# A change to a kernel

A Trainium2 kernel in Tile. Each change is traced through the code before it is run; then its result is given, and at the end why.

## The reference

~~~python
import jax, jax.numpy as jnp
from jax import lax
import numpy as np
D_MODEL = 1024
BATCH = 1
SEQ = 1024
DEPTH = 1
D_MIX = D_MODEL
D_A = D_MIX // 2
D_B = D_MIX - D_A
HEADS_A = 4
HEAD_DIM_A = D_A // HEADS_A
HEADS_B = 8
CHUNK = 128
CONV_B_WIDTH = 31
D_FF = 2816
CONV_F_WIDTH = 3
D_IN = 2 * D_A + 2 * D_B
LN_EPS = 1e-5
DEEPNORM_ALPHA = (2.0 * DEPTH) ** 0.25
DEEPNORM_BETA = (8.0 * DEPTH) ** -0.25
kernel_name = "hybrid_sgu_conformer_convffn_deepnorm"
def _layernorm(x, g, b):
    xf = x.astype(jnp.float32)
    mu = jnp.mean(xf, axis=-1, keepdims=True)
    var = jnp.mean(jnp.square(xf - mu), axis=-1, keepdims=True)
    y = (xf - mu) * lax.rsqrt(var + LN_EPS)
    return (y * g.astype(jnp.float32) + b.astype(jnp.float32)).astype(x.dtype)
def _causal_depthwise_conv(x, w, b):
    k = w.shape[0]
    y = lax.conv_general_dilated(
        x, w[:, None, :].astype(x.dtype), window_strides=(1,),
        padding=[(k - 1, 0)], dimension_numbers=("NWC", "WIO", "NWC"),
        feature_group_count=x.shape[-1])
    return y + b
def setup_inputs(seed: int = 0) -> dict:
    key = jax.random.key(seed)
    ks = jax.random.split(key, 24)
    f32 = jnp.float32
    nrm = lambda k, shape, s: jax.random.normal(k, shape, f32) * s
    gain = lambda k, shape: 1.0 + nrm(k, shape, 0.02)
    return {
        "x": jax.random.normal(ks[0], (BATCH, SEQ, D_MODEL), f32),
        "w_in": nrm(ks[1], (D_MODEL, D_IN), D_MODEL ** -0.5),
        "b_in": nrm(ks[2], (D_IN,), 0.02),
        "ln_a_g": gain(ks[3], (HEADS_A, HEAD_DIM_A)),
        "ln_a_b": nrm(ks[4], (HEADS_A, HEAD_DIM_A), 0.02),
        "w_spatial": nrm(ks[5], (HEADS_A, CHUNK, CHUNK), CHUNK ** -0.5),
        "b_spatial": gain(ks[6], (HEADS_A, CHUNK)),
        "conv_b_w": nrm(ks[7], (CONV_B_WIDTH, D_B), CONV_B_WIDTH ** -0.5),
        "conv_b_b": nrm(ks[8], (D_B,), 0.02),
        "ln_b_g": gain(ks[9], (D_B,)),
        "ln_b_b": nrm(ks[10], (D_B,), 0.02),
        "w_out": nrm(ks[11], (D_MIX, D_MODEL), D_MIX ** -0.5 * DEEPNORM_BETA),
        "b_out": nrm(ks[12], (D_MODEL,), 0.02),
        "ln1_g": gain(ks[13], (D_MODEL,)),
        "ln1_b": nrm(ks[14], (D_MODEL,), 0.02),
        "w_up": nrm(ks[15], (D_MODEL, 2 * D_FF), D_MODEL ** -0.5),
        "conv_f_w": nrm(ks[16], (CONV_F_WIDTH, 2 * D_FF), CONV_F_WIDTH ** -0.5),
        "conv_f_b": nrm(ks[17], (2 * D_FF,), 0.02),
        "w_down": nrm(ks[18], (D_FF, D_MODEL), D_FF ** -0.5 * DEEPNORM_BETA),
        "ln2_g": gain(ks[19], (D_MODEL,)),
        "ln2_b": nrm(ks[20], (D_MODEL,), 0.02),
    }
def _token_mixing(x, w_in, b_in, ln_a_g, ln_a_b, w_spatial, b_spatial,
                  conv_b_w, conv_b_b, ln_b_g, ln_b_b, w_out, b_out):
    bsz, seq, _ = x.shape
    n_chunks = seq // CHUNK
    h = x @ w_in + b_in
    za, zb = h[..., :2 * D_A], h[..., 2 * D_A:]
    za = jax.nn.gelu(za, approximate=False)
    u, v = za[..., :D_A], za[..., D_A:]
    v = _layernorm(v.reshape(bsz, seq, HEADS_A, HEAD_DIM_A), ln_a_g, ln_a_b)
    v = v.reshape(bsz, n_chunks, CHUNK, HEADS_A, HEAD_DIM_A)
    causal = jnp.tril(jnp.ones((CHUNK, CHUNK), dtype=w_spatial.dtype))
    ws = w_spatial * causal
    sv = jnp.einsum("hts,bcshd->bcthd", ws, v) + b_spatial.T[None, None, :, :, None]
    y_a = u * sv.reshape(bsz, seq, D_A)
    a_b, g_b = zb[..., :D_B], zb[..., D_B:]
    yb = a_b * jax.nn.sigmoid(g_b)
    yb = _causal_depthwise_conv(yb, conv_b_w, conv_b_b)
    y_b = jax.nn.silu(_layernorm(yb, ln_b_g, ln_b_b))
    y = jnp.concatenate([y_a, y_b], axis=-1)
    return y @ w_out + b_out
def _conv_ffn(x, w_up, conv_f_w, conv_f_b, w_down):
    h = _causal_depthwise_conv(x @ w_up, conv_f_w, conv_f_b)
    gate, val = h[..., :D_FF], h[..., D_FF:]
    return (jax.nn.silu(gate) * val) @ w_down
def reference(x, w_in, b_in, ln_a_g, ln_a_b, w_spatial, b_spatial, conv_b_w, conv_b_b,
              ln_b_g, ln_b_b, w_out, b_out, ln1_g, ln1_b, w_up, conv_f_w, conv_f_b,
              w_down, ln2_g, ln2_b):
    for _ in range(DEPTH):
        mix = _token_mixing(x, w_in, b_in, ln_a_g, ln_a_b, w_spatial, b_spatial,
                            conv_b_w, conv_b_b, ln_b_g, ln_b_b, w_out, b_out)
        x = _layernorm(DEEPNORM_ALPHA * x + mix, ln1_g, ln1_b)
        ffn = _conv_ffn(x, w_up, conv_f_w, conv_f_b, w_down)
        x = _layernorm(DEEPNORM_ALPHA * x + ffn, ln2_g, ln2_b)
    return x
_first_inputs = setup_inputs
def setup_inputs(seed=0):
    import zlib
    import numpy as np
    out = dict(_first_inputs(seed))
    spreads = {}
    factors = {'b_in': 6.759,
     'ln_a_g': 8.0,
     'ln_a_b': 8.0,
     'b_spatial': 8.0,
     'conv_b_b': 7.041,
     'ln_b_g': 8.0,
     'ln_b_b': 8.0,
     'b_out': 3.441,
     'ln1_b': 2.753,
     'conv_f_b': 7.042,
     'ln2_g': 2.835,
     'ln2_b': 2.95}
    for name, (base, spread) in spreads.items():
        noise = np.random.default_rng([zlib.crc32(name.encode()), seed]).standard_normal(out[name].shape)
        drawn = base * np.exp(spread * noise) if base else spread * noise
        out[name] = __import__('jax').numpy.asarray(drawn.astype(out[name].dtype))
    for name, factor in factors.items():
        out[name] = (out[name] * factor).astype(out[name].dtype)
    return out
_narrow_inputs = setup_inputs
def setup_inputs(seed=0):
    out = dict(_narrow_inputs(seed))
    wider = {'ln_a_g': 8.09,
     'ln_a_b': 8.6,
     'b_spatial': 5.33,
     'ln_b_g': 4.86,
     'ln_b_b': 4.64,
     'b_out': 3.39,
     'ln2_g': 3.15,
     'ln2_b': 3.19}
    for name, times in wider.items():
        mean = out[name].mean()
        out[name] = (mean + times * (out[name] - mean)).astype(out[name].dtype)
    return out
_drawn_inputs = setup_inputs
def setup_inputs(seed=0):
    import zlib
    import numpy as np
    out = dict(_drawn_inputs(seed))
    spreads = {}
    factors = {}
    for name, (base, spread) in spreads.items():
        noise = np.random.default_rng([zlib.crc32(name.encode()), seed]).standard_normal(out[name].shape)
        drawn = base * np.exp(spread * noise) if base else spread * noise
        out[name] = __import__('jax').numpy.asarray(drawn.astype(out[name].dtype))
    for name, factor in factors.items():
        out[name] = (out[name] * factor).astype(out[name].dtype)
    return out
~~~

## The kernel

This version passes the check below. Parts that the changes do not touch are left out, as marked.

~~~python
import numpy as np
import concourse.bacc as bacc
import concourse.bass as bass
import concourse.tile as tile
from concourse import mybir
from concourse.bass_utils import run_bass_kernel_spmd
from concourse.masks import make_identity
F32 = mybir.dt.float32
F32R = mybir.dt.float32r
AF = mybir.ActivationFunctionType
ALU = mybir.AluOpType
PSUM = bass.MemoryType.PSUM
P = 128
D = 1024
S = 1024
KT = D // P
NF = 22
KW = 31
PAD = KW - 1
EPS = 1e-5
ALPHA = 2.0 ** 0.25
GROUP = 2
NOFF = 8
PRIO = 400
FILL = 16
C_BIN = 0
C_LAG = C_BIN + 16
C_LAB = C_LAG + 4
C_CBW = C_LAB + 4
C_CBB = C_CBW + 4 * KW
C_LBG = C_CBB + 4
C_LBB = C_LBG + 4
C_CFW = C_LBB + 4
C_CFB = C_CFW + 2 * NF * 3
C_END = C_CFB + 2 * NF
def build(tc, xT, x, w_in, w_out, w_up, w_down, cvec, wsT, rows, bsp, out):
    nc = tc.nc
    ts = lambda i, n: slice(i * n, (i + 1) * n)
    with tc.tile_pool(name="const", bufs=1) as cp, tc.tile_pool(name="w", bufs=1) as wp, tc.tile_pool(
        name="a", bufs=16
    ) as ap_, tc.tile_pool(name="xr", bufs=8) as xp, tc.tile_pool(name="r", bufs=3) as rp, tc.tile_pool(
        name="st", bufs=3
    ) as stp, tc.tile_pool(name="mm", bufs=2, space=PSUM) as mmp:
        cv = cp.tile([P, C_END], F32, name="cv")
        ident = cp.tile([P, P], F32, name="ident")
        def col(i):
            return cv[:, i : i + 1]
        def A(dt, name, shape=(P, 1024)):
            return ap_.tile(list(shape), dt, tag="A", name=name)
        def load(src, name, pool=None, tag="raw", eng=None):
            t = (pool or wp).tile([P, 1024], F32, tag=tag, name=name, **({"bufs": 3} if tag == "raw" else {}))
            nc.sync.dma_start(t, src)
            return t
        last_pool = [None]
        def split(raw, hi, lo, hi_eng, lo_eng):
            if hi_eng is nc.scalar:
                nc.scalar.copy(hi, raw)
            else:
                hi_eng.tensor_copy(hi, raw)
            lo_eng.tensor_tensor(out=lo, in0=raw, in1=hi.bitcast(F32), op=ALU.subtract)
            if lo_eng is nc.gpsimd:
                last_pool[0] = nc.cur_bb.bb.instructions[-1]
        def wsplit(raw, name, lo_eng=None):
            hi = wp.tile([P, 1024], F32R, tag="whi", name=f"{name}h", bufs=2)
            lo = wp.tile([P, 1024], F32R, tag="wlo", name=f"{name}l", bufs=2)
            split(raw, hi, lo, nc.scalar, lo_eng or nc.gpsimd)
            return hi, lo
        epst = cp.tile([P, 1], F32, name="epst")
        def rstd_row(mv, name, shift):
            ve = stp.tile([P, 4], F32, tag="row", name=f"row{name}", bufs=4)
            hv, sd, y, t = (ve[:, i : i + 1] for i in range(4))
            v = nc.vector
            nc.scalar.activation(sd, mv[:, 1:2], AF.Sqrt, bias=epst)
            v.tensor_scalar(out=hv, in0=mv[:, 1:2], scalar1=-0.5, scalar2=-0.5 * EPS, op0=ALU.mult, op1=ALU.add)
            v.reciprocal(y, sd)
            v.scalar_tensor_tensor(out=t, in0=y, scalar=hv, in1=y, op0=ALU.mult, op1=ALU.mult)
            v.scalar_tensor_tensor(out=y, in0=t, scalar=1.5, in1=y, op0=ALU.add, op1=ALU.mult)
            if not shift:
                return y, None
            v.scalar_tensor_tensor(out=sd, in0=mv[:, 0:1], scalar=-1.0, in1=y, op0=ALU.mult, op1=ALU.mult)
            return y, sd
        def rstd(var, mu, n, name):
            hv, y, t, nb = (
                stp.tile([P, n], F32, tag=f"{q}{n}", name=f"{q}{name}", bufs=2) for q in ("hv", "y", "t", "nb")
# ... lines 85 to 94 left out
        with tc.tile_pool(name="b", bufs=16) as bp, tc.tile_pool(name="ps", bufs=2, space=PSUM) as psp:
            def misc(name, shape=(P, 512)):
                return psp.tile(list(shape), F32, tag="misc", name=name)
# ... lines 98 to 100 left out
            warm = wp.tile([P, 1024], F32, tag="raw", name="warm", bufs=3)
            warmr = wp.tile([P, 1024], F32R, tag="whi", name="warmr", bufs=2)
            nc.vector.memset(warm[:, 0:512], 0.0)
            nc.vector.tensor_copy(warmr[:, 0:512], warm[:, 0:512])
            wps = psp.tile([P, 512], F32, tag="cacc", name="warmps")
            for _ in range(6):
                nc.tensor.matmul(wps, warmr[:, 0:P], warmr[:, 0:512], start=True, stop=True)
            def raw_w(i):
                w_raw[i] = wp.tile([P, 1024], F32, tag="raw", name=f"wr{i}", bufs=3)
                w_hl[i] = (
                    wp.tile([P, 1024], F32R, tag="whi", name=f"w{i}h", bufs=2),
                    wp.tile([P, 1024], F32R, tag="wlo", name=f"w{i}l", bufs=2),
                )
            def part_w(i, a, b, eng):
                nc.sync.dma_start(w_raw[i][:, a:b], w_in[order[i]][:, a:b])
                split(w_raw[i][:, a:b], w_hl[i][0][:, a:b], w_hl[i][1][:, a:b], nc.scalar, eng)
            def part_x(k, a, b):
                if a == 0:
                    xraw[k] = A(F32, f"xraw{k}")
                    xhi[k] = bp.tile([P, 1024], F32R, tag="B", name=f"xhi{k}")
                    xlo[k] = bp.tile([P, 1024], F32R, tag="B", name=f"xlo{k}")
                nc.sync.dma_start(xraw[k][:, a:b], xT[k][:, a:b])
                split(xraw[k][:, a:b], xhi[k][:, a:b], xlo[k][:, a:b], nc.scalar, nc.vector)
# ... lines 124 to 139 left out
            for j in range(4):
                t = xp.tile([P, PAD + S], F32, tag="x", name=f"ybin{j}")
                nc.gpsimd.memset(t[:, 0:PAD], 0.0)
                ybin.append(t)
            wraw = rp.tile([P, 2, 4, P], F32, tag="R", name="wsraw")
            whl = rp.tile([P, 2, 4, P], F32R, tag="R", name="wshl")
            ones = cp.tile([P, P], F32, name="ones")
            onesr = cp.tile([P, P], F32R, name="onesr")
# ... lines 148 to 166 left out
            def mm_steps(ps, w, ks, rhs_hi, rhs_lo, halves=(0, 1)):
                hi, lo = w
                for k in ks:
                    for wt, xt, first in ((hi, rhs_hi, True), (hi, rhs_lo, False), (lo, rhs_hi, False)):
                        for hf in halves:
                            nc.tensor.matmul(
                                ps[hf] if isinstance(ps, list) else ps[:, ts(hf, 512)], wt[:, ts(k, P)], xt(k, hf),
                                start=first and k == 0, stop=(not first) and wt is lo and k == KT - 1,
                            )
# ... lines 176 to 178 left out
            def conv_part(j, hf):
                xin, off = ybin[j], hf * 512
                n = next(i for i, p in enumerate(pairs) if (j, hf) in p)
                if n not in ptile:
                    ptile[n] = [
                        xp.tile([P, 1054], F32, tag="x", name=f"part{n}_{i}")[:, 0:1024].rearrange(
# ... lines 185 to 191 left out
                for k in range(1, 1 + NOFF):
# ... lines 193 to 197 left out
                    t = tb[:, k % 2]
                    nc.scalar.activation(t, src, AF.Copy, scale=w)
                    nc.gpsimd.tensor_tensor(out=part, in0=part, in1=t, op=ALU.add)
                parts[j, hf] = part
            def conv(j, hf):
                xin, off = ybin[j], hf * 512
                acc = psp.tile([P, 512], F32, tag="cacc", name=f"acc{j}_{hf}")
                w = lambda k: col(C_CBW + j * KW + k)
                xs = lambda k: xin[:, off + k : off + k + 512]
                first = parts.get((j, hf))
                if first is None:
                    nc.scalar.activation(acc, xs(KW - 1), AF.Identity, bias=col(C_CBB + j), scale=w(KW - 1))
                    taps = list(range(KW - 2, -1, -1))
                    first = acc
                else:
                    taps = list(range(KW - 1, NOFF, -1)) + [0]
                for n, k in enumerate(taps):
                    nc.vector.scalar_tensor_tensor(
                        out=xs(0) if k == 0 else acc, in0=xs(k), scalar=w(k), in1=first if n == 0 else acc,
                        op0=ALU.mult, op1=ALU.add,
                    )
                    yield
            pairs = [((0, 0), (0, 1)), ((1, 0), (2, 0)), ((3, 0), (1, 1)), ((2, 1), (3, 1))]
            avail = -1
            def conv_queue():
                for n, (a, b) in enumerate(pairs):
                    while max(a[0], b[0]) > avail:
                        yield False
                    ga, gb = conv(*a), conv(*b)
                    live = [ga, gb]
                    while live:
                        for g in list(live):
                            try:
                                next(g)
                                yield True
                            except StopIteration:
                                live.remove(g)
                    done.append(a)
                    done.append(b)
            done = []
            queue = conv_queue()
            def fill(n):
                for _ in range(n):
                    if not next(queue, False):
                        break
            yb_hl = {}
            def ln_b(hf):
                xn = []
                for c in range(2):
                    if hf == 0:
                        xn.append(A(F32, f"xn{hf}_{c}", (P, 2, 512)))
                    else:
                        xn.append(wp.tile([P, 2, 512], F32, tag=("whi", "wlo")[c], name=f"xn{hf}_{c}", bufs=2))
                xn = [xn[c // 2][:, c % 2] for c in range(4)]
                st = stp.tile([P, 4, 6], F32, tag="bst", name=f"bst{hf}")
                mv = stp.tile([P, 4, 2], F32, tag="bmv", name=f"bmv{hf}")
                for c in range(4):
                    tp = misc(f"tb{hf}_{c}")
                    for j in range(4):
                        nc.tensor.transpose(tp[:, ts(j, P)], ybin[j][:, hf * 512 + c * P : hf * 512 + (c + 1) * P], ident)
                    nc.scalar.copy(xn[c], tp)
                    nc.vector.bn_stats(st[:, c], tp)
                for c in range(4):
                    nc.vector.bn_aggr(mv[:, c], st[:, c])
                yield
                r, nb = rstd(mv[:, :, 1], mv[:, :, 0], 4, f"b{hf}")
                for c in range(4):
                    nc.scalar.activation(xn[c], xn[c], AF.Identity, bias=nb[:, c : c + 1], scale=r[:, c : c + 1])
                yield
                hi = [A(F32R, f"ybh{hf}_{i}", (P, 2, 512)) for i in range(2)]
                lo = [A(F32R, f"ybl{hf}_{i}", (P, 2, 512)) for i in range(2)]
                yb_hl[hf] = (hi, lo)
                for j in range(4):
                    tb = misc(f"tt{hf}_{j}")
                    for c in range(4):
                        nc.tensor.transpose(tb[:, ts(c, P)], xn[c][:, ts(j, P)], ident)
                    yo = ybin[j][:, ts(hf, 512)]
                    nc.scalar.activation(yo, tb, AF.Silu, bias=col(C_LBB + j), scale=col(C_LBG + j))
                    split(yo, hi[j // 2][:, j % 2], lo[j // 2][:, j % 2], nc.scalar, nc.gpsimd)
                    yield
            ya_hl = {}
            def sgu_norm(hs):
                st = stp.tile([P, 16, 6], F32, tag="ast", name=f"ast{hs[0]}", bufs=1)
                mv = stp.tile([P, 16, 2], F32, tag="amv", name=f"amv{hs[0]}", bufs=1)
                for n, h in enumerate(hs):
                    vt = vts[h]
                    tps = []
                    for g in range(2):
                        tp = misc(f"tv{h}_{g}", (P, 4, P))
                        for c in range(4):
                            nc.tensor.transpose(tp[:, c], vt[:, ts(g * 4 + c, P)], ident)
                        for c in range(4):
                            nc.vector.bn_stats(st[:, n * 8 + g * 4 + c], tp[:, c])
                        nc.scalar.copy(vt[:, ts(g, 512)], tp.rearrange("p c d -> p (c d)"))
                for c in range(16):
                    nc.vector.bn_aggr(mv[:, c], st[:, c])
                yield
                r, nb = rstd(mv[:, :, 1], mv[:, :, 0], 16, f"a{hs[0]}")
                yield
                for n, h in enumerate(hs):
                    vn = vts[h]
                    for c in range(8):
                        i = n * 8 + c
                        vc = vn[:, ts(c, P)]
                        nc.scalar.activation(vc, vc, AF.Identity, bias=nb[:, i : i + 1], scale=r[:, i : i + 1])
                    hi = A(F32R, f"vnh{h}", (P, 8, P))
                    lo = A(F32R, f"vnl{h}", (P, 8, P))
                    v3 = vn.rearrange("p (c d) -> p c d", c=8)
                    split(v3, hi, lo, nc.scalar, nc.gpsimd)
                    vhl[h] = (hi, lo)
            def sgu_gate(h, vhl, u):
                vhi, vlo = vhl
                for g in range(2):
                    sv = misc(f"sv{h}_{g}", (P, 4, P))
                    for c in range(4):
                        for i, (a, b) in enumerate(((vhi, 0), (vhi, 1), (vlo, 0))):
                            nc.tensor.matmul(sv[:, c], a[:, g * 4 + c], whl[:, b, h], start=i == 0, stop=i == 2)
                    uu = u[:, ts(g, 512)]
                    nc.vector.scalar_tensor_tensor(
                        out=sv, in0=sv, scalar=col(C_LAG + h),
                        in1=wraw[:, 1, h].rearrange("p (o t) -> p o t", o=1).broadcast_to([P, 4, P]), op0=ALU.mult,
                        op1=ALU.add,
                    )
                    nc.vector.tensor_tensor(
                        out=uu, in0=sv.rearrange("p c t -> p (c t)"), in1=uu, op=ALU.mult
                    )
                    if h % 2 == 0:
                        ya_hl[h // 2, g] = (
                            A(F32R, f"yah{h}_{g}", (P, 2, 512)),
                            A(F32R, f"yal{h}_{g}", (P, 2, 512)),
                        )
                    hi, lo = ya_hl[h // 2, g]
                    split(uu, hi[:, h % 2], lo[:, h % 2], nc.scalar, nc.gpsimd)
            def glu(j, pg, pa):
                sg = A(F32, f"sg{j}")
                nc.scalar.activation(sg, pg, AF.Sigmoid, bias=col(C_BIN + 12 + j))
                for i, p in enumerate(pa if isinstance(pa, list) else [pa]):
                    n = 512 if isinstance(pa, list) else 1024
                    nc.vector.scalar_tensor_tensor(
                        out=ybin[j][:, PAD + i * n : PAD + (i + 1) * n], in0=p, scalar=col(C_BIN + 8 + j),
                        in1=sg[:, ts(i, n)], op0=ALU.add, op1=ALU.mult,
                    )
            def prefetch(i):
                if i < 16:
                    w_raw[i] = load(w_in[order[i]], f"wr{i}")
            def presplit(i):
                if i < 16:
                    w_hl[i] = wsplit(w_raw[i], f"w{i}")
            pss = {}
            pss[0] = mmp.tile([P, 1024], F32, tag="mm", name="ps0")
# ... lines 348 to 350 left out
            w_hl[2] = (A(F32R, "w2h"), A(F32R, "w2l"))
            split(w_raw[2], *w_hl[2], nc.scalar, nc.gpsimd)
            for k in range(KT):
                for i in range(2):
# ... lines 355 to 358 left out
            lnb0 = ln_b(0)
            vhl, us, vts, norms, late = {}, {}, {}, {}, []
            fill(FILL)
            for i in range(2, 16):
                prefetch(i + 2)
                presplit(i + 1)
                ct = order[i]
                ps = mmp.tile([P, 1024], F32, tag="mm", name=f"ps{i}")
                pss[i] = ps
                mm_steps(ps, w_hl[i], range(KT), x_hi, x_lo)
                if ct >= 8:
                    if ct < 12:
                        with tc.high_priority(offset=PRIO):
                            glu(ct - 8, pss[i - 1], ps)
                        avail = ct - 8
                        for j, hf in {9: [(1, 0)], 10: [(2, 0)], 11: [(3, 0), (1, 1), (2, 1), (3, 1)]}[ct]:
                            late.append((j, hf))
                elif ct >= 4:
                    h = ct - 4
                    with tc.high_priority(offset=PRIO):
                        vts[h] = A(F32, f"vt{h}")
                        nc.scalar.activation(vts[h], ps, AF.Gelu, bias=col(C_BIN + ct))
                        if h == 1:
                            norms[0] = sgu_norm([0, 1])
                            next(norms[0])
                        if h == 2:
                            next(norms[0])
                        if h == 3:
                            norms[1] = sgu_norm([2, 3])
                            next(norms[1])
                            next(norms[0], None)
                else:
                    h = ct
                    with tc.high_priority(offset=PRIO):
                        us[h] = A(F32, f"u{h}")
                        nc.scalar.activation(us[h], ps, AF.Gelu, bias=col(C_BIN + ct))
                        if h == 0:
                            next(norms[1])
                            sgu_gate(0, vhl[0], us[0])
                        if h == 1:
                            sgu_gate(1, vhl[1], us[1])
                            next(norms[1], None)
                            next(lnb0)
                        if h == 2:
                            sgu_gate(2, vhl[2], us[2])
                            next(lnb0)
                        if h == 3:
                            sgu_gate(3, vhl[3], us[3])
                if late:
                    conv_part(*late.pop(0))
                fill(FILL)
            wo = {}
            def load_wo(k, lo_eng):
                raw = load(w_out[k], f"wor{k}")
                if k == korder[0]:
                    wo[k] = wsplit(raw, f"wo{k}", lo_eng)
                    return
                hi = bp.tile([P, 1024], F32R, tag="B", name=f"woh{k}")
                lo = bp.tile([P, 1024], F32R, tag="B", name=f"wol{k}")
                split(raw, hi, lo, nc.scalar, lo_eng)
                wo[k] = (hi, lo)
            korder = [0, 1, 2, 4, 5, 6, 7, 3]
            for n, k in enumerate(korder):
                with tc.high_priority(offset=PRIO):
                    load_wo(k, nc.vector if n % 2 else nc.gpsimd)
            while (3, 0) not in done and next(queue, False):
                pass
            with tc.high_priority(offset=PRIO):
                for _ in lnb0:
                    pass
            fill(1000)
            brow = rp.tile([P, 1024], F32, tag="R", name="brow")
            nc.sync.dma_start(brow, rows[0:1].broadcast_to([P, 1024]))
            nc.vector.tensor_scalar(out=brow, in0=brow, scalar1=1.0 / ALPHA, scalar2=None, op0=ALU.mult)
            xs_ = {}
            def load_res(s):
                t = xp.tile([P, PAD + S], F32, tag="x", name=f"xres{s}")
                nc.sync.dma_start(t[:, 0:1024], x[s])
                with tc.issue_after(last_pool[0]):
                    nc.gpsimd.tensor_tensor(out=t[:, 0:1024], in0=t[:, 0:1024], in1=brow, op=ALU.add)
                xs_[s] = t[:, 0:1024]
            for s in range(4):
                load_res(s)
            g1 = rp.tile([P, 1024], F32, tag="R", name="g1row")
            b1 = rp.tile([P, 1024], F32, tag="R", name="b1row")
            nc.sync.dma_start(g1, rows[1:2].broadcast_to([P, 1024]))
            nc.sync.dma_start(b1, rows[2:3].broadcast_to([P, 1024]))
            def ytile(k, s):
                j, hf, so = k % 4, s // 4, s % 4
                if k < 4:
                    return [t[:, j % 2, ts(so, P)] for t in ya_hl[j // 2, hf]]
                return [t[j // 2][:, j % 2, ts(so, P)] for t in yb_hl[hf]]
            def out_steps(po, s, k, first, last):
                yh, yl = ytile(k, s)
                wh, wl = wo[k]
                for i, (a, b) in enumerate(((yh, wh), (yh, wl), (yl, wh))):
                    for hf in range(2):
                        nc.tensor.matmul(
                            po[:, ts(hf, 512)], a, b[:, ts(hf, 512)], start=first and i == 0, stop=last and i == 2
                        )
            x1h, x1l = {}, {}
            def ln_rows(t, ps, name, shift=True):
                st = stp.tile([P, 2, 6], F32, tag="lst", name=f"lst{name}")
                mv = stp.tile([P, 2], F32, tag="lmv", name=f"lmv{name}")
                nc.vector.scalar_tensor_tensor(out=t, in0=t, scalar=ALPHA, in1=ps, op0=ALU.mult, op1=ALU.add)
                for i in range(2):
                    nc.vector.bn_stats(st[:, i], t[:, ts(i, 512)])
                nc.vector.bn_aggr(mv, st)
                return (*rstd_row(mv, name, shift), mv[:, 0:1])
            def ln1(s, po):
                t = xs_[s]
                if s < 4:
                    r, nb = ln_rows(t, po, f"l1_{s}")[:2]
                    nc.scalar.activation(t, t, AF.Identity, bias=nb, scale=r)
                    nc.gpsimd.tensor_tensor(out=t, in0=t, in1=g1, op=ALU.mult)
                    nc.gpsimd.tensor_tensor(out=t, in0=t, in1=b1, op=ALU.add)
                    return
                r, _, mu = ln_rows(t, po, f"l1_{s}", False)
                nc.vector.scalar_tensor_tensor(out=t, in0=t, scalar=mu, in1=g1, op0=ALU.subtract, op1=ALU.mult)
                nc.vector.scalar_tensor_tensor(out=t, in0=t, scalar=r, in1=b1, op0=ALU.mult, op1=ALU.add)
            def x1_T(s):
# ... lines 480 to 484 left out
                for g in range(2):
                    tp = psp.tile([P, 4, P], F32, tag=("misc", "cacc")[g], name=f"x1t{s}_{g}")
# ... lines 487 to 494 left out
            for s in range(2):
                po[s] = mmp.tile([P, 1024], F32, tag="mm", name=f"po{s}")
# ... lines 497 to 504 left out
            for s in range(2, 8):
                if s >= 4:
                    load_res(s)
                po[s] = mmp.tile([P, 1024], F32, tag="mm", name=f"po{s}")
# ... lines 509 to 514 left out
            def up_prefetch(i):
                if i < 2 * NF:
                    ct = i // 2 + (i % 2) * NF
                    up_raw[i] = load(w_up[ct], f"ur{i}")
            def up_split(i, fp=None):
                if i == 2:
                    up_w[i] = [fp.tile([P, 1024], F32R, tag="h", name=f"u2{q}", bufs=7) for q in "hl"]
                    split(up_raw[i], *up_w[i], nc.scalar, nc.gpsimd)
                elif i < 2 * NF:
                    up_w[i] = wsplit(up_raw[i], f"u{i}")
# ... lines 525 to 531 left out
            for i in range(2):
                ups[i] = mmp.tile([P, 1024], F32, tag="mm", name=f"up{i}")
# ... lines 534 to 539 left out
            mm_steps(ups[0], up_w[0], range(KT), f_hi, f_lo, (1,))
            with tc.issue_after(nc.cur_bb.bb.instructions[-1]):
                mm_steps(ups[1], up_w[1], range(KT), f_hi, f_lo, (1,))
        with tc.tile_pool(name="f", bufs=1) as fp, tc.tile_pool(name="dn", bufs=2, space=PSUM) as dnp:
            wd = {}
            def down_w(f):
                raw = load(w_down[f], f"dr{f}")
                if f == NF - 1:
                    hi, lo = A(F32R, f"dh{f}"), A(F32R, f"dl{f}")
                else:
                    hi = fp.tile([P, 1024], F32R, tag="wd", name=f"dh{f}", bufs=6)
                    lo = fp.tile([P, 1024], F32R, tag="wd", name=f"dl{f}", bufs=6)
                split(raw, hi, lo, nc.scalar, nc.gpsimd)
                wd[f] = (hi, lo)
            def conv3(i, ps, halves=False):
                ct = i // 2 + (i % 2) * NF
                c = fp.tile([P, 1024], F32, tag="c", name=f"c{i}", bufs=3)
                w = lambda k: col(C_CFW + 3 * ct + k)
                for a, b in ((0, 512), (512, 1024)) if halves else ((0, 1024),):
                    nc.scalar.activation(c[:, a:b], ps[:, a:b], AF.Identity, bias=col(C_CFB + ct), scale=w(2))
                    for k, sh in ((1, 1), (0, 2)):
                        o = max(a, sh)
                        nc.vector.scalar_tensor_tensor(
                            out=c[:, o:b], in0=ps[:, o - sh : b - sh], scalar=w(k), in1=c[:, o:b], op0=ALU.mult,
                            op1=ALU.add,
                        )
                return c
            hh = {}
            def gate_val(f, g, v):
                if f == NF - 1:
                    hi, lo = A(F32R, f"hh{f}"), A(F32R, f"hl{f}")
                    for a, b in ((0, 512), (512, 1024)):
                        nc.vector.tensor_tensor(out=g[:, a:b], in0=g[:, a:b], in1=v[:, a:b], op=ALU.mult)
                        split(g[:, a:b], hi[:, a:b], lo[:, a:b], nc.scalar, nc.vector)
                else:
                    hi = fp.tile([P, 1024], F32R, tag="h", name=f"hh{f}", bufs=7)
                    lo = fp.tile([P, 1024], F32R, tag="h", name=f"hl{f}", bufs=7)
                    nc.vector.tensor_tensor(out=g, in0=g, in1=v, op=ALU.mult)
                    split(g, hi, lo, nc.scalar, nc.gpsimd)
                hh[f] = (hi, lo)
            def down_mm(pd, s, fs, hf, first, last):
                for f in fs:
                    for i, (a, b) in enumerate(((0, 0), (0, 1), (1, 0))):
                        nc.tensor.matmul(
                            pd[hf] if isinstance(pd, list) else pd[:, ts(hf, 512)],
                            hh[f][a][:, ts(s, P)], wd[f][b][:, ts(hf, 512)],
                            start=first and f == fs[0] and i == 0, stop=last and f == fs[-1] and i == 2,
                        )
            def down(fs, first):
                for s in range(8):
                    pd = dnp.tile([P, 1024], F32, tag="dn", name=f"pd{fs[0]}_{s}")
                    t = xs_[s]
                    for hf in range(2):
                        down_mm(pd, s, fs, hf, True, True)
                    if first:
                        nc.vector.scalar_tensor_tensor(out=t, in0=t, scalar=ALPHA, in1=pd, op0=ALU.mult, op1=ALU.add)
                    else:
                        nc.vector.tensor_tensor(out=t, in0=pd, in1=t, op=ALU.add)
            def down_last(fs):
                g2 = rp.tile([P, 1024], F32, tag="R", name="g2row")
                b2 = rp.tile([P, 1024], F32, tag="R", name="b2row")
                nc.sync.dma_start(g2, rows[3:4].broadcast_to([P, 1024]))
                nc.sync.dma_start(b2, rows[4:5].broadcast_to([P, 1024]))
                pds = {}
                def open_(s):
                    if s == 7:
                        pds[s] = [
                            dnp.tile([P, 512], F32, tag="dn", name="pe7a"),
                            mmp.tile([P, 512], F32, tag="mm", name="pe7b"),
                        ]
                    elif s % 4 < 2:
                        pds[s] = dnp.tile([P, 1024], F32, tag="dn", name=f"pe{s}")
                    else:
                        pds[s] = mmp.tile([P, 1024], F32, tag="mm", name=f"pe{s}")
                def finish(s):
                    pd, t = pds[s], xs_[s]
                    st = stp.tile([P, 2, 6], F32, tag="lst", name=f"fst{s}")
                    mv = stp.tile([P, 2], F32, tag="lmv", name=f"fmv{s}")
                    if s < 7:
                        if isinstance(pd, list):
                            for hf in range(2):
                                th = t[:, ts(hf, 512)]
                                nc.vector.tensor_tensor(out=th, in0=pd[hf], in1=th, op=ALU.add)
                        else:
                            nc.vector.tensor_tensor(out=t, in0=pd, in1=t, op=ALU.add)
                        for hf in range(2):
                            nc.vector.bn_stats(st[:, hf], t[:, ts(hf, 512)])
                        nc.vector.bn_aggr(mv, st)
                        r, nb = rstd_row(mv, f"l2_{s}", True)
                        nc.scalar.activation(t, t, AF.Identity, bias=nb, scale=r)
                        e = nc.vector if s in (3, 4) else nc.gpsimd
                        e.tensor_tensor(out=t, in0=t, in1=g2, op=ALU.mult)
                        nc.gpsimd.tensor_tensor(out=t, in0=t, in1=b2, op=ALU.add)
                        nc.sync.dma_start(out[s], t)
                        return
                    for hf in range(2):
                        ph = pd[hf]
                        nc.vector.tensor_tensor(out=ph, in0=ph, in1=t[:, ts(hf, 512)], op=ALU.add)
                        nc.vector.bn_stats(st[:, hf], ph)
                    nc.vector.bn_aggr(mv, st)
                    r, _ = rstd_row(mv, f"l2_{s}", False)
                    for hf in range(2):
                        nc.vector.scalar_tensor_tensor(
                            out=pd[hf], in0=pd[hf], scalar=mv[:, 0:1], in1=g2[:, ts(hf, 512)], op0=ALU.subtract,
                            op1=ALU.mult,
                        )
                    for hf in range(2):
                        nc.vector.scalar_tensor_tensor(
                            out=t[:, ts(hf, 512)], in0=pd[hf], scalar=r, in1=b2[:, ts(hf, 512)], op0=ALU.mult,
                            op1=ALU.add,
                        )
                        nc.sync.dma_start(out[s][:, ts(hf, 512)], t[:, ts(hf, 512)])
                for s in range(8):
                    open_(s)
                    for hf in range(2):
                        down_mm(pds[s], s, fs, hf, True, True)
                    finish(s)
            groups = [list(range(i, i + GROUP)) for i in range(0, NF - 4, GROUP)] + [list(range(NF - 4, NF))]
            starts = {g[0]: n for n, g in enumerate(groups)}
            up_prefetch(2)
            up_split(2, fp)
            down_w(0)
            down_w(1)
            for f in range(NF):
                gi, vi = 2 * f, 2 * f + 1
                if f > 0:
                    for i in (gi, vi):
# ... lines 667 to 669 left out
                        ups[i] = mmp.tile([P, 1024], F32, tag="mm", name=f"up{i}")
                        if f == NF - 1:
                            for hf in range(2):
                                mm_steps(ups[i], up_w[i], range(KT), f_hi, f_lo, (hf,))
                            if i == gi:
                                down_w(f)
                        else:
                            mm_steps(ups[i], up_w[i], range(KT), f_hi, f_lo)
                        if i == gi:
                            cg = conv3(gi, ups[gi])
                            nc.scalar.activation(cg, cg, AF.Silu)
                else:
                    cg = conv3(gi, ups[gi], True)
                    nc.scalar.activation(cg, cg, AF.Silu)
                cval = conv3(vi, ups[vi], f in (0, NF - 1))
# ... lines 685 to 693 left out
def kernel(**inputs):
    a = {n: np.asarray(v, np.float32) for n, v in inputs.items()}
    c = np.ascontiguousarray
    def cols(v):
        return v.reshape(-1, P).T
# ... lines 699 to 726 left out
    aps = [nc.dram_tensor(f"in_{n}", v.shape, F32, kind="ExternalInput").ap() for n, v in arrays.items()]
    out = nc.dram_tensor("out_y", (KT, P, D), F32, kind="ExternalOutput").ap()
# ... lines 729 to 733 left out
~~~

## The check

Each version is built for the chip and then run in the instruction-level simulator with its race detector on. The run must end, and the outputs must be finite and agree with the reference within bounds. A version can fail by a data race, a semaphore race, a deadlock, NaN or inf, wrong values, a read of memory that it has not written, or a refusal by the build. The simulator fills memory that was never written with NaN and refuses most reads of bytes that still belong to an earlier tile. Tile gives a tile its slot at its first write; tiles of one tag take their slots in the order in which the code first writes them, while other ready work may be reordered; a deadlock over slots is found when the kernel is built.

## Change 1, to the kernel above

~~~diff
--- before.py
+++ after.py
@@ -20,9 +20,9 @@
 EPS = 1e-5
 ALPHA = 2.0 ** 0.25
 GROUP = 2
-NOFF = 8
+NOFF = 7
 PRIO = 400
-FILL = 16
+FILL = 10
 C_BIN = 0
 C_LAG = C_BIN + 16
 C_LAB = C_LAG + 4
@@ -577,12 +577,11 @@
                     nc.vector.tensor_tensor(out=g, in0=g, in1=v, op=ALU.mult)
                     split(g, hi, lo, nc.scalar, nc.gpsimd)
                 hh[f] = (hi, lo)
-            def down_mm(pd, s, fs, hf, first, last):
+            def down_mm(pd, s, fs, c0, c1, first, last):
                 for f in fs:
                     for i, (a, b) in enumerate(((0, 0), (0, 1), (1, 0))):
                         nc.tensor.matmul(
-                            pd[hf] if isinstance(pd, list) else pd[:, ts(hf, 512)],
-                            hh[f][a][:, ts(s, P)], wd[f][b][:, ts(hf, 512)],
+                            pd, hh[f][a][:, ts(s, P)], wd[f][b][:, c0:c1],
                             start=first and f == fs[0] and i == 0, stop=last and f == fs[-1] and i == 2,
                         )
             def down(fs, first):
@@ -590,7 +589,7 @@
                     pd = dnp.tile([P, 1024], F32, tag="dn", name=f"pd{fs[0]}_{s}")
                     t = xs_[s]
                     for hf in range(2):
-                        down_mm(pd, s, fs, hf, True, True)
+                        down_mm(pd[:, ts(hf, 512)], s, fs, hf * 512, hf * 512 + 512, True, True)
                     if first:
                         nc.vector.scalar_tensor_tensor(out=t, in0=t, scalar=ALPHA, in1=pd, op0=ALU.mult, op1=ALU.add)
                     else:
@@ -600,12 +599,14 @@
                 b2 = rp.tile([P, 1024], F32, tag="R", name="b2row")
                 nc.sync.dma_start(g2, rows[3:4].broadcast_to([P, 1024]))
                 nc.sync.dma_start(b2, rows[4:5].broadcast_to([P, 1024]))
-                pds = {}
+                pds, last_dve = {}, []
+                cuts = [(0, 512), (512, 768), (768, 1024)]
                 def open_(s):
                     if s == 7:
                         pds[s] = [
                             dnp.tile([P, 512], F32, tag="dn", name="pe7a"),
-                            mmp.tile([P, 512], F32, tag="mm", name="pe7b"),
+                            mmp.tile([P, 256], F32, tag="mm", name="pe7b"),
+                            dnp.tile([P, 256], F32, tag="dn", name="pe7c"),
                         ]
                     elif s % 4 < 2:
                         pds[s] = dnp.tile([P, 1024], F32, tag="dn", name=f"pe{s}")
@@ -613,46 +614,72 @@
                         pds[s] = mmp.tile([P, 1024], F32, tag="mm", name=f"pe{s}")
                 def finish(s):
                     pd, t = pds[s], xs_[s]
-                    st = stp.tile([P, 2, 6], F32, tag="lst", name=f"fst{s}")
+                    st = stp.tile([P, 4, 6], F32, tag="fst", name=f"fst{s}")
                     mv = stp.tile([P, 2], F32, tag="lmv", name=f"fmv{s}")
-                    if s < 7:
-                        if isinstance(pd, list):
-                            for hf in range(2):
-                                th = t[:, ts(hf, 512)]
-                                nc.vector.tensor_tensor(out=th, in0=pd[hf], in1=th, op=ALU.add)
-                        else:
-                            nc.vector.tensor_tensor(out=t, in0=pd, in1=t, op=ALU.add)
+                    if s == 6:
+                        sm = stp.tile([P, 2], F32, tag="fsm", name="fsm")
+                        nc.vector.scalar_tensor_tensor(
+                            out=t, in0=t, scalar=1.0, in1=pd, op0=ALU.mult, op1=ALU.add, accum_out=sm[:, 0:1]
+                        )
+                        nc.vector.tensor_scalar(
+                            out=mv[:, 0:1], in0=sm[:, 0:1], scalar1=-1.0 / D, scalar2=None, op0=ALU.mult
+                        )
+                        sq = fp.tile([P, 1024], F32, tag="c", name="sq", bufs=3)
+                        nc.scalar.activation(sq, t, AF.Square, bias=mv[:, 0:1], accum_out=sm[:, 1:2])
+                        nc.vector.scalar_tensor_tensor(
+                            out=pd, in0=t, scalar=mv[:, 0:1], in1=g2, op0=ALU.add, op1=ALU.mult
+                        )
+                        nc.vector.tensor_scalar(
+                            out=mv[:, 1:2], in0=sm[:, 1:2], scalar1=1.0 / D, scalar2=None, op0=ALU.mult
+                        )
+                        r, _ = rstd_row(mv, f"l2_{s}", False)
+                        last_dve.append(nc.cur_bb.bb.instructions[-1])
+                    elif s < 7:
+                        nc.vector.tensor_tensor(out=t, in0=pd, in1=t, op=ALU.add)
                         for hf in range(2):
                             nc.vector.bn_stats(st[:, hf], t[:, ts(hf, 512)])
-                        nc.vector.bn_aggr(mv, st)
-                        r, nb = rstd_row(mv, f"l2_{s}", True)
-                        nc.scalar.activation(t, t, AF.Identity, bias=nb, scale=r)
-                        e = nc.vector if s in (3, 4) else nc.gpsimd
-                        e.tensor_tensor(out=t, in0=t, in1=g2, op=ALU.mult)
+                        nc.vector.bn_aggr(mv, st[:, 0:2])
+                        if s >= 3:
+                            r, _ = rstd_row(mv, f"l2_{s}", False)
+                            nc.vector.scalar_tensor_tensor(
+                                out=t, in0=t, scalar=mv[:, 0:1], in1=g2, op0=ALU.subtract, op1=ALU.mult
+                            )
+                        else:
+                            r, nb = rstd_row(mv, f"l2_{s}", True)
+                            nc.scalar.activation(t, t, AF.Identity, bias=nb, scale=r)
+                            nc.gpsimd.tensor_tensor(out=t, in0=t, in1=g2, op=ALU.mult)
+                    if s < 7:
+                        if s >= 3:
+                            nc.scalar.activation(t, pd if s == 6 else t, AF.Copy, scale=r)
                         nc.gpsimd.tensor_tensor(out=t, in0=t, in1=b2, op=ALU.add)
                         nc.sync.dma_start(out[s], t)
                         return
-                    for hf in range(2):
-                        ph = pd[hf]
-                        nc.vector.tensor_tensor(out=ph, in0=ph, in1=t[:, ts(hf, 512)], op=ALU.add)
-                        nc.vector.bn_stats(st[:, hf], ph)
+                    for i, (ph, (a, b)) in enumerate(zip(pd, cuts)):
+                        with tc.issue_after(last_dve[0]):
+                            nc.vector.tensor_tensor(out=ph, in0=ph, in1=t[:, a:b], op=ALU.add)
+                        for c in range(a // 256, b // 256):
+                            nc.vector.bn_stats(st[:, c], ph[:, c * 256 - a : c * 256 - a + 256])
                     nc.vector.bn_aggr(mv, st)
                     r, _ = rstd_row(mv, f"l2_{s}", False)
-                    for hf in range(2):
+                    for ph, (a, b) in zip(pd, cuts):
                         nc.vector.scalar_tensor_tensor(
-                            out=pd[hf], in0=pd[hf], scalar=mv[:, 0:1], in1=g2[:, ts(hf, 512)], op0=ALU.subtract,
-                            op1=ALU.mult,
-                        )
-                    for hf in range(2):
+                            out=ph, in0=ph, scalar=mv[:, 0:1], in1=g2[:, a:b], op0=ALU.subtract, op1=ALU.mult
+                        )
+                    for ph, (a, b) in zip(pd, cuts):
                         nc.vector.scalar_tensor_tensor(
-                            out=t[:, ts(hf, 512)], in0=pd[hf], scalar=r, in1=b2[:, ts(hf, 512)], op0=ALU.mult,
-                            op1=ALU.add,
-                        )
-                        nc.sync.dma_start(out[s][:, ts(hf, 512)], t[:, ts(hf, 512)])
+                            out=t[:, a:b], in0=ph, scalar=r, in1=b2[:, a:b], op0=ALU.mult, op1=ALU.add
+                        )
+                        if b != 768:
+                            a = min(a, 512)
+                            nc.sync.dma_start(out[s][:, a:b], t[:, a:b])
                 for s in range(8):
                     open_(s)
-                    for hf in range(2):
-                        down_mm(pds[s], s, fs, hf, True, True)
+                    if s < 7:
+                        for hf in range(2):
+                            down_mm(pds[s][:, ts(hf, 512)], s, fs, *[(0, 512), (512, 1024)][hf], True, True)
+                    else:
+                        for ph, (a, b) in zip(pds[s], cuts):
+                            down_mm(ph, s, fs, a, b, True, True)
                     finish(s)
             groups = [list(range(i, i + GROUP)) for i in range(0, NF - 4, GROUP)] + [list(range(NF - 4, NF))]
             starts = {g[0]: n for n, g in enumerate(groups)}
~~~

### Trace

1. The diff, hunk by hunk.
- Constants: `NOFF` 8→7 changes the tap split between `conv_part` and `conv`. `FILL` 16→10 changes how many queue steps each `fill` traces.
- `down_mm`: takes an output AP and columns `c0:c1`. `down` passes 512-column halves.
- `open_(7)`: three PSUM tiles, 512 (dn), 256 (mm), 256 (dn).
- `finish`: new tags `fst` and `fsm`, and `sq` in tag `c`. s=6 uses accumulator sums, s=3..5 are centred on VectorE, and s=7 works in three cuts with `issue_after`.
- The final loop passes halves or cuts to `down_mm`.

2. Does NOFF=7 still cover each tap once? `conv_part` loops `range(1, 1 + NOFF)`, which is 1..7. `conv` with a partial takes `range(KW - 1, NOFF, -1)`, which is 30..8 (23 taps), plus `[0]`. Tap 0 stays last, as its in-place write `out=xs(0)` requires. That gives 31 taps in all if the partly left-out lines of `conv_part` follow the printed bounds. A partial-fed convolution now yields 24 times and one without a partial yields 30 times, since its first tap comes before any yield.

3. What depends on how far the queue has got? `ln_b(0)` up to its first `yield` transposes `ybin[j][:, hf * 512 + c * P : ...]` for j=0..3. It expects columns 0:512 of each to hold the convolution result. That result is written only by the last step of `conv(j, 0)`, `out=xs(0) if k == 0 else acc`. Tile derives dependencies from the order in which code is traced, so that step must be traced before `next(lnb0)`. The first `next(lnb0)` sits under `if h == 1` in the u branch.

4. Position of that call. `order` itself is left out. The uses of `pss[i - 1]`, `vhl[0]` and `norms[1]` fit 12,8,13,9,14,10,15,11,4,5,6,7,0,1,2,3, so h=1 falls at i=13. The fills before it are the one ahead of the loop and those ending i=2..12, 12 calls. Even with u1 at the very last index, i=15, there could be only 14 calls.

5. The queue before the change, FILL=16. Pair 0 needs 60 steps: 16, 32, 48, then 60 at i=4, where it stops because pair 1 needs `avail` 2. Pair 1 has 2×23=46 steps: 16 at i=5, 32 at i=6, and 46 at i=7 with 2 left for pair 2, because `avail` is 3 by then. Pair 2 reaches 18 at i=8, 34 at i=9, and 46 at i=10. So (3,0) is complete before i=13, and the old constant met the requirement.

6. The queue after the change, FILL=10. The count is 10 before the loop, 20 at i=2, 30 at i=3, 40 at i=4, 50 at i=5, and 60 at i=6, ending pair 0. Pair 1 now needs 48 steps: 10 at i=7, 20, 30, 40 at i=8..10, and 48 at i=11 with 2 over. Pair 2, `((3, 0), (1, 1))`, then stands at 12 of 48 at the end of i=12. The generators alternate, so (3,0) has had 6 of its 24 taps traced. Its k=0 tap is step 47 of the pair, 155 overall, against 120 available.

7. Could the left-out parts rescue this? If (0,0) and (0,1) also had partials, (3,0) would need 48+48+47=143 steps. The most generous index gives 14×10=140. Neither assumption closes the gap by itself or with the other. A hidden extra drain would have to be in the omitted preamble, but pair 1 waits for `avail` 2 and pair 2 for `avail` 3, and these are set in the printed loop at ct=10 and ct=11. Nothing printed between ct=11 and h=1 drains more than `fill(FILL)`.

8. Does the later guard help? `while (3, 0) not in done and next(queue, False)` comes after the loop. By then the first section of `ln_b(0)` has already traced its transposes and `bn_stats`, and the h=2 step has normalised them. The guard finishes the convolution, but its result is not transposed again for hf=0.

9. What is read instead? `ybin[3][:, 0:512]` holds 30 zeros from `nc.gpsimd.memset(t[:, 0:PAD], 0.0)` and GLU values from `glu(3, ...)`, both traced by i=7. The bytes are initialised, belong to the live tile, and are finite. Tile orders the later tap-0 write after these reads. There is no race and no unwritten read, only wrong data: one quarter of the channels is unconvolved and delayed by 30 positions, for tokens 0..511. Their mean and variance enter the layernorm for all 512 channels. The enlarged `ln_b_g`, and after it `w_out`, then carry the error through both norms, which is far from rounding size.

10. Do the late writes break something else? The tap-0 write to `ybin[3][:, 0:512]` is traced in the guard loop, while the Silu write `yo` and its split are traced after it in `for _ in lnb0`. Hence the Silu output survives, computed from the wrong `xn`. The (3,1) convolution reads columns from 512 upwards and is untouched.

11. PSUM in the tail. The dn sequence is pe0, pe1, pe4, pe5, pe7a, pe7c: pe7c takes pe5's slot, whose reader in `finish(5)` precedes it. pe7b takes pe3's slot in mm, likewise read earlier. pe6 stays in the other mm slot. Each matmul output is 512 or 256 columns within one bank, and the three s=7 accumulations lie in three different tiles. No cycle appears.

12. Tail arithmetic and operands. At s=6 `sm[:, 0:1]` is the row sum and mv0 is −mean. Square with bias −mean accumulates the centred squares, and `pd` becomes (t−mean)·g2. mv1 is the variance, then Copy scales by r and b2 is added. At s=3..5 it is (t−mean)·g2·r+b2. VectorE takes `pd` as its only PSUM tensor input, and GpSimd sees only SBUF. ACT reading `pd` is legal, as the Trainium skill's PSUM page lists ScalarE reads.

13. s=7: the cuts give statistics chunks 0,1 | 2 | 3, so all four `st` rows are written with 256 elements each. The stores are 0:512 and, with `a = min(768, 512)`, 512:1024, both after their writes. `last_dve[0]` is set at s=6, and that VectorE instruction precedes the s=7 adds, so the edge points backwards. The new small tiles add little space.

14. Weighing. The tail rewrite traces clean. The reduced FILL leaves (3,0) unconvolved when `ln_b(0)` reads it, fixed by trace order and so the same on every schedule. The build and the race detector have nothing to object to there. The forecast is a complete run with finite output that misses the reference.

Verdict before the run: it gives wrong values (chance of passing: 4 in 100).

### Result

The version gave wrong values.

~~~text
output 0 (1, 1024, 1024): relative error 2.647e-01 (under 2e-2 is asked for); farthest at (0, 312, 971): 3.4495415687561035 for -3.3565778732299805
~~~

## Trying a fix

Steps 3 and 6 find it: with `FILL = 10`, `next(lnb0)` transposes `ybin[3]` before the final tap of `conv(3, 0)` is traced. The message's token 312 lies in the affected 0..511, and 2.647e-01 exceeds 2e-2. Repair: drain pair 2 first, keeping both constants.

~~~diff
--- before.py
+++ after.py
@@ -390,4 +390,7 @@
                 else:
                     h = ct
+                    if h == 1:
+                        while (3, 0) not in done and next(queue, False):
+                            pass
                     with tc.high_priority(offset=PRIO):
                         us[h] = A(F32, f"u{h}")
~~~

The loop traces every tap of (3,0) before the h=1 block reads the four first halves. `avail` is 3 and `late` is likely empty by then, so it cannot stop short. The order of tiles within each tag stays as it was. The risk is a changed schedule meeting a slot wait, or an error in the rewritten tail that the wrong values hid; both look small. Chance of passing: 89 in 100.

The patched version passed the check.

The run confirms that tracing (3,0) to its end before `next(lnb0)` removes the wrong values, and that the rewritten tail passes this check; the patched version was not run on a chip. It cures the fault. Since `done` is filled per pair, (1,1) is traced early too, which gives up the even spread of ten steps there. The later guard for (3,0) is now idle. That `late` is empty rests on the inferred `order`, and it has no part in whether the drain stops short: `conv_queue` yields False only on `avail`, which the printed line for ct=11 sets to 3.

## Why change 1 failed

`ln_b(0)` sees a convolution only if its final `xs(0)` write was traced before the transposes, because Tile takes dependencies from trace order. In the first kernel only the pace of `FILL = 16` kept that order; no line before the first `next(lnb0)` asked whether (3,0) was done. The wrong data flow is in the program itself, so a chip would compute it too (not run).

The trace in hindsight. The forecast before the first run was right. Step 6 decided it, with 120 steps traced against 155 needed; its numbers recount. Step 5 is false in "46 at i=10". In the first kernel, with the inferred `order`, the two steps left at i=7 start both (3,0) and (1,1), while `late.pop(0)` hands (1,1) to `conv_part` only at i=8. So (1,1) runs without a partial for 30 steps, pair 2 needs 53, and it stands at 50 at i=10. Step 5's conclusion holds, since the last (3,0) step is number 45. Step 4 inferred the left-out `order`, and step 7 reasoned around a left-out preamble; the failing result fits both, and so does the pass of the patched version. The close of step 2 leans on unseen `conv_part` lines.

To carry over. When a change alters how many generator steps are traced ahead of a consumer, by the steps per loop trip, the length of the generators or the consumer's place, count the steps traced before each consumer is traced and compare them with the step that writes its input; a drain loop placed after the consumer does not help.
